# A change to a kernel

A Trainium2 kernel in Tile. Each change is traced through the code before it is run; then its result is given, and at the end why.

## The inputs

From the reference program:

~~~python
D_MODEL = 1024
BATCH = 1
SEQ = 512
DEPTH = 1
DEC_BATCH = 8
DEC_SEQ = 16
PAST_LEN = 1024
CHUNK = 64
A_GROUPS = 4
A_GDIM = 64
A_WIDTH = A_GROUPS * A_GDIM
SGU_LEN = 128
B_HEADS = 4
B_DK = 64
B_DV = 2 * B_DK
B_WIDTH = B_HEADS * B_DV
B_QK = B_HEADS * 2 * B_DK
QBLK = 128
C_HEADS = 4
C_DK = 64
C_DV = 64
C_WIDTH = C_HEADS * C_DV
CONV_W = 4
C_QKV = C_HEADS * (2 * C_DK + C_DV)
D_MIX = A_WIDTH + B_WIDTH + C_WIDTH
P_A = 2 * A_WIDTH
P_B = 2 * B_QK + B_WIDTH
P_C = C_QKV + C_WIDTH + 2 * C_HEADS
P_IN = P_A + P_B + P_C
PEER_HEADS = 8
PEER_NKEYS = 128
PEER_N = PEER_NKEYS * PEER_NKEYS
PEER_DQ = 256
PEER_TOPK = 16
PEER_BLOCK = 512
DN_ALPHA = (2 * DEPTH) ** 0.25
DN_BETA = (8 * DEPTH) ** -0.25
LN_EPS = 1e-5
kernel_name = "hybrid_stream_encoder_step"
_first_inputs = setup_inputs
_narrow_inputs = setup_inputs
~~~

The reference program's inputs, by name, type and shape:

~~~text
x_prompt: float32 [1, 512, 1024]
x_sample: float32 [8, 16, 1024]
cache_k: float32 [1, 8, 1024, 4, 128]
cache_v: float32 [1, 8, 1024, 4, 128]
state_gdn: float32 [1, 8, 4, 64, 64]
state_conv: float32 [1, 8, 3, 768]
c_prompt: float32 [1, 1024]
c_sample: float32 [8, 1024]
w_ada: float32 [1, 1024, 6144]
b_ada: float32 [1, 6144]
w_in: float32 [1, 1024, 3080]
sgu_ln_g: float32 [1, 4, 64]
sgu_ln_b: float32 [1, 4, 64]
sgu_w: float32 [1, 4, 128, 128]
sgu_b: float32 [1, 4, 128]
lam_q1: float32 [1, 64]
lam_k1: float32 [1, 64]
lam_q2: float32 [1, 64]
lam_k2: float32 [1, 64]
diff_norm_g: float32 [1, 128]
conv_w: float32 [1, 4, 768]
gdn_a_log: float32 [1, 4]
gdn_dt_bias: float32 [1, 4]
gdn_norm_g: float32 [1, 64]
w_out: float32 [1, 1024, 1024]
ln1_g: float32 [1, 1024]
ln1_b: float32 [1, 1024]
peer_wq: float32 [1, 1024, 2048]
peer_keys: float32 [1, 8, 2, 128, 128]
expert_u: float32 [1, 16384, 1024]
expert_v: float32 [1, 16384, 1024]
ln2_g: float32 [1, 1024]
ln2_b: float32 [1, 1024]
~~~

## The kernel

This version passes the check below. Parts that the changes do not touch are left out, as marked.

~~~python
import itertools
import math
from contextlib import ExitStack
import numpy as np
import concourse.bacc as bacc
import concourse.bass as bass
import concourse.tile as tile
from concourse import mybir
from concourse.bass_utils import run_bass_kernel_spmd
F32 = mybir.dt.float32
F32R = mybir.dt.float32r
BF16 = mybir.dt.bfloat16
U32 = mybir.dt.uint32
AF = mybir.ActivationFunctionType
ALU = mybir.AluOpType
AX = mybir.AxisListType
PSUM = bass.MemoryType.PSUM
DRAM = bass.MemoryType.DRAM
P = 128
D = 1024
NT = 5
NTOK = 640
NP = 512
NB = 8
TS = 16
PAST = 1024
NK = PAST + TS
ALPHA = 2.0 ** 0.25
EPS = 1e-5
LAM0 = 0.8 - 0.6 * math.exp(-0.3 * 0)
SLOPES = [2.0 ** (-2.0 * (h + 1)) for h in range(4)]
LEVELS = [1, 2, 4, 8, 16, 32]
NEG = -1e30
_C = {}
# ... lines 35 to 37 left out
    cols, parts, at = {}, [], 0
    def put(name, a):
        nonlocal at
        a = np.ascontiguousarray(a, np.float32).reshape(P, -1)
        cols[name] = (at, at + a.shape[1])
        parts.append(a)
        at += a.shape[1]
# ... lines 45 to 48 left out
    sel = np.zeros((P, 9))
# ... lines 50 to 74 left out
        same = (k // c) == (i // c)
# ... lines 76 to 85 left out
CST, COLS, NC_, NM_ = _consts()
def layout(I):
    f = lambda n: np.asarray(I[n])
    c = np.ascontiguousarray
    A = {}
# ... lines 91 to 95 left out
    same = ((r // 32)[:, None] == (i // 32)[None, :]) & ((r % TS)[:, None] == (i % 32)[None, :])
# ... lines 97 to 111 left out
    A["sgub"] = np.concatenate([bs, np.tile(bs[:TS], (NB, 1))], 1)
# ... lines 113 to 127 left out
OUTS = [
# ... lines 129 to 133 left out
]
def lanes(*gens):
    live = [[st, i, g, sc] for i, (g, st, sc) in enumerate(gens)]
    while live:
        live.sort(key=lambda r: (r[0], r[1]))
        r = live[0]
        try:
            c = next(r[2])
            r[0] += (1.0 if c is None else c) * r[3]
        except StopIteration:
            live.pop(0)
def body(tc, I, O, stop=None, dbg=None):
# ... lines 146 to 149 left out
    def T(pool, shape, tag, dt=F32, **kw):
        uid[0] += 1
        return pool.tile(list(shape), dt, tag=tag, name=f"{tag}_{uid[0]}", **kw)
    def pool(st, name, bufs=1, side="left"):
        return st.enter_context(tc.tile_pool(name=name, bufs=bufs, side=side, reuse_waits="tile"))
    def pspool(st, name):
        return st.enter_context(tc.tile_pool(name=name, bufs=1, space=PSUM, reuse_waits="tile"))
    def dump(name, ap, sl=None):
        if name in dbg:
            nc.sync.dma_start(out=dbg[name] if sl is None else dbg[name][sl], in_=ap)
    V, S, G, PE = nc.vector, nc.scalar, nc.gpsimd, nc.tensor
    def mm(out, lhsT, rhs, start=True, stop=True, **kw):
        PE.matmul(out, lhsT=lhsT, rhs=rhs, start=start, stop=stop, **kw)
    cp = pool(es, "cp")
    wk = pool(es, "wk", bufs=2)
    dp = es.enter_context(tc.tile_pool(name="dp", bufs=1, space=DRAM))
# ... lines 166 to 168 left out
    def C(name):
        a, b = COLS[name]
        return cst[:, a:b] if a < NC_ else mask[0][:, a - NC_:b - NC_]
    ident = C("ident")
    def transpose(out, in_):
        PE.transpose(out, in_, ident)
# ... lines 175 to 177 left out
        V.tensor_scalar(out=x, in0=v, scalar1=add, scalar2=None, op0=ALU.add)
        y = T(wk, [P, n], f"rqy{tag}", U32)
        V.tensor_scalar(out=y, in0=x.bitcast(U32), scalar1=1, scalar2=None, op0=ALU.logical_shift_right)
        V.tensor_scalar(out=y, in0=y, scalar1=-1.0, scalar2=1597463007.0, op0=ALU.mult, op1=ALU.add)
# ... lines 182 to 190 left out
    def ln_norm(out, x, tag):
        st = T(wk, [P, 2, 6], tag + "st")
        for h in range(2):
            V.bn_stats(out=st[:, h, :], in_=x[:, h * 512:h * 512 + 512])
        mv = T(wk, [P, 2], tag + "mv")
        V.bn_aggr(out=mv, in_=st)
        rs = T(wk, [P, 1], tag + "rs")
        rsqrt(rs, mv[:, 1:2], EPS, tag)
        V.tensor_scalar(out=out, in0=x, scalar1=mv[:, 0:1], scalar2=rs, op0=ALU.subtract, op1=ALU.mult)
    def split(raw, hi, lo, e_lo):
        S.copy(out=hi, in_=raw)
        e_lo.tensor_tensor(out=lo, in0=raw, in1=hi.bitcast(F32), op=ALU.subtract)
# ... lines 203 to 205 left out
    def tok_out(pair, t):
        return pair[0][t * P:(t + 1) * P, :] if t < 4 else pair[1]
    rw = pool(es, "rw")
# ... lines 209 to 214 left out
    def M(n):
        m_at[0] += n
        assert m_at[0] <= D
        return misc[:, m_at[0] - n:m_at[0]]
# ... lines 219 to 237 left out
    def yc(t, a, b):
        if t == 4:
            return ycs[:, a:b]
        return ya[:, t, a:b] if b <= 256 else ycp[t][:, a - 256:b - 256]
    def vtok(t, a, b):
        return vt[:, t, a:b] if t < 4 else vts.rearrange("p h d -> p (h d)")[:, a:b]
# ... lines 244 to 249 left out
    def xbuf(shape, dt=F32):
        uid[0] += 1
        t = rg.tile([P, D], F32, tag="x", name=f"x_{uid[0]}", bufs=3)
        n = int(np.prod(shape[1:]))
        v = t[0:shape[0], 0:n]
        if len(shape) == 3:
            v = v.rearrange("p (a b) -> p a b", a=shape[1])
        return v
    RAW = 8 * 264
    def load(ap):
        t = T(rg, [P, RAW], "raw", bufs=3)
        v = t[:, 0:ap.shape[1] * ap.shape[2]].rearrange("p (a b) -> p a b", a=ap.shape[1])
        nc.sync.dma_start(out=v, in_=ap)
        return v
# ... lines 264 to 284 left out
    def fbank():
        return T(pp, [P, 512], "fp", bufs=3)
# ... lines 287 to 293 left out
    def ada_mm(pm, w, r):
        for g in range(4):
            mm(pm[32 * g:32 * g + 32, :], cT[:, 4 * r + g, :], w[:, g, :], r == 0, r == 1)
# ... lines 297 to 307 left out
        S.copy(out=ms, in_=pm)
        yield
        pt = fbank()
# ... lines 311 to 316 left out
        V.tensor_scalar(out=modT[:, w4, half * 4:half * 4 + 4, :], in0=src,
                        scalar1=1.0 if which in (1, 4) else 0.0, scalar2=None, op0=ALU.add)
    def tail_off(gens):
        keep = []
        for g in gens:
            try:
                next(g)
                keep.append(g)
            except StopIteration:
                pass
        gens[:] = keep
    pend = []
    def x_tile(t):
        nc.sync.dma_start(out=xns[t], in_=I["x"][t * P:(t + 1) * P, :])
        ln_norm(xns[t], xns[t], "ln")
# ... lines 332 to 350 left out
    def split_w(raw):
        hi = T(rg, [P, RAW], "whi", F32R)
        lo = T(rg, [P, RAW], "wlo", F32R)
        n = raw.shape[1] * raw.shape[2]
        v = [x[:, 0:n].rearrange("p (a b) -> p a b", a=8) for x in (hi, lo)]
        split(raw, v[0], v[1], G)
        return v
    def unit_tok(w, t, n):
        pt = T(pp, [P, 512], "mm", bufs=4)
        r = slice(t * P, (t + 1) * P)
        k = 0
        for a, b in ((hTh, w[0]), (hTl, w[0]), (hTh, w[1])):
            for dc in range(8):
                mm(pt[:, 0:n], a[:, dc, r], b[:, dc, 0:n], k == 0, k == 23)
                k += 1
        return pt
    def unit_feat(w, c0):
        b2 = [T(pp, [P, 512], "mm", bufs=4) for _ in range(2)]
        k = 0
        for a, b in ((w[0], hTh), (w[0], hTl), (w[1], hTh)):
            for dc in range(8):
                for s in range(2):
                    mm(b2[s][:, 0:320], a[:, dc, c0:c0 + P], b[:, dc, 320 * s:320 * s + 320], k == 0, k == 23)
                k += 1
        return b2
    def f_z(pt, t, c):
        S.activation(zs[:, t, :], pt[:, 0:256], AF.Silu)
        V.tensor_copy(out=ab[:, t, :], in_=pt[:, 256:264])
        return
        yield
# ... lines 381 to 384 left out
        S.copy(out=pre[:, 3:323], in_=b2[0][:, 0:320])
        S.copy(out=pre[:, 323:515], in_=b2[1][:, 0:192])
        G.tensor_copy(out=prs[:, :, 0:3], in_=sconv[:, cc])
        S.copy(out=prs[:, :, 3:3 + TS], in_=b2[1][:, 192:320].rearrange("p (b t) -> p b t", b=NB))
        G.tensor_copy(out=tails[:, cc, 0:3], in_=pre[:, NP:NP + 3])
        G.tensor_copy(out=tails[:, cc, 3:27].rearrange("p (b t) -> p b t", b=NB), in_=prs[:, :, TS:TS + 3])
# ... lines 391 to 398 left out
        pt, pu = fbank(), fbank()
        for t in range(NT):
            transpose((pt[:, t * P:(t + 1) * P] if t < 4 else pu[:, 0:P]), cv[:, t * P:(t + 1) * P])
        V.tensor_copy(out=qkv[:, 0:4, cc * P:(cc + 1) * P], in_=pt.rearrange("p (t c) -> p t c", t=4))
        S.copy(out=qkv[:, 4, cc * P:(cc + 1) * P], in_=pu[:, 0:P])
    def f_u(pt, t, c):
        S.activation(yc(t, 0, 256), pt[:, 0:256], AF.Gelu_apprx_tanh)
        return
        yield
# ... lines 408 to 421 left out
        V.tensor_tensor(out=vg, in0=vg, in1=lng, op=ALU.mult)
        V.tensor_tensor(out=vg, in0=vg, in1=lnb, op=ALU.add)
# ... lines 424 to 434 left out
    def f_k(pt, t, c):
        kt = T(rg, [P, 256], "kt", bufs=3)
        S.copy(out=kt, in_=pt[:, 0:256])
        nc.scalar.dma_start(out=tok_out(nk_out, t)[:, 256 * c:256 * c + 256], in_=kt)
        yield
        pk = fbank()
        for h in range(2):
            transpose(pk[:, h * P:(h + 1) * P], kt[:, h * P:(h + 1) * P])
        dst = kT[:, 2 * c:2 * c + 2, t * P:(t + 1) * P] if t < 4 else kTs[:, 2 * c:2 * c + 2, :]
        V.tensor_copy(out=dst, in_=pk[:, 0:256].rearrange("p (h t) -> p h t", h=2))
    def f_v(pt, t, c):
        dst = vtok(t, 256 * c, 256 * c + 256)
        S.copy(out=dst, in_=pt[:, 0:256])
        nc.scalar.dma_start(out=tok_out(nv_out, t)[:, 256 * c:256 * c + 256], in_=dst)
        return
        yield
    def f_q(b2, h):
        S.activation(qT[:, h, 0:320], b2[0][:, 0:320], AF.Copy, scale=0.125)
        V.tensor_scalar(out=qT[:, h, 320:512], in0=b2[1][:, 0:192], scalar1=0.125, scalar2=None, op0=ALU.mult)
        V.tensor_scalar(out=qTs[:, h, :], in0=b2[1][:, 192:320], scalar1=0.125, scalar2=None, op0=ALU.mult)
        return
        yield
# ... lines 457 to 461 left out
    def fetch(i):
        if i < len(jobs):
            if jobs[i] == "ada":
                loaded[i] = [load(I["wada"][na[0], r]) for r in range(2)]
                na[0] += 1
            else:
                loaded[i] = load(I["w_z"] if jobs[i][0] == "z" else I["w_a"][jobs[i][0]])
    def prep(i):
        while i < len(jobs) and jobs[i] == "ada":
            i += 1
        if i < len(jobs) and i not in ready:
            ready[i] = split_w(loaded.pop(i))
# ... lines 474 to 479 left out
    def h_tile(t):
        hm = xbuf([P, 8, P])
        modulate(hm, xns[t], t, 0, 1, fbank)
        r = slice(t * P, (t + 1) * P)
        split(hm, hTh[:, :, r], hTl[:, :, r], V)
# ... lines 485 to 489 left out
        def bc4(ap):
            return ap.unsqueeze(1).to_broadcast([P, NT, 4])
# ... lines 492 to 494 left out
        V.tensor_tensor(out=xa, in0=ab[:, :, 0:4], in1=bc4(dtb), op=ALU.add)
        V.tensor_scalar(out=xm, in0=xa, scalar1=-1.0, scalar2=None, op0=ALU.mult)
        V.tensor_tensor(out=xm, in0=xm, in1=xa, op=ALU.max)
        S.activation(xe, xm, AF.Exp, scale=-1.0)
        V.tensor_scalar(out=xm, in0=xe, scalar1=2.0, scalar2=None, op0=ALU.add)
        V.reciprocal(out=xm, in_=xm)
        V.tensor_tensor(out=xe, in0=xe, in1=xm, op=ALU.mult)
        V.tensor_tensor(out=xm, in0=xe, in1=xe, op=ALU.mult)
        pol = T(wk, [P, NT, 4], "pol", bufs=1)
        V.tensor_scalar(out=pol, in0=xm, scalar1=1.0 / 17.0, scalar2=None, op0=ALU.mult)
        for q in (15, 13, 11, 9, 7, 5, 3):
            V.scalar_tensor_tensor(out=pol, in0=pol, scalar=1.0 / q, in1=xm, op0=ALU.add, op1=ALU.mult)
        V.scalar_tensor_tensor(out=pol, in0=pol, scalar=1.0, in1=xe, op0=ALU.add, op1=ALU.mult)
        V.tensor_scalar(out=xa, in0=xa, scalar1=0.0, scalar2=None, op0=ALU.max)
        V.scalar_tensor_tensor(out=xa, in0=pol, scalar=2.0, in1=xa, op0=ALU.mult, op1=ALU.add)
        ea = T(wk, [P, 4], "ea", bufs=1)
        S.activation(ea, alog, AF.Exp)
        V.tensor_scalar(out=ea, in0=ea, scalar1=-1.0, scalar2=None, op0=ALU.mult)
        V.tensor_tensor(out=g_all, in0=xa, in1=bc4(ea), op=ALU.mult)
        S.activation(beta, ab[:, :, 4:8], AF.Exp, scale=-1.0)
        V.tensor_scalar(out=beta, in0=beta, scalar1=1.0, scalar2=None, op0=ALU.add)
        V.reciprocal(out=beta, in_=beta)
        lq = T(wk, [P, 2, 64], "lq", bufs=1)
        V.tensor_tensor(out=lq, in0=small[:, 512:640].rearrange("p (a d) -> p a d", a=2),
                        in1=small[:, 640:768].rearrange("p (a d) -> p a d", a=2), op=ALU.mult)
        l2 = T(wk, [P, 2], "l2", bufs=1)
        V.tensor_reduce(out=l2, in_=lq, axis=AX.X, op=ALU.add)
        S.activation(l2, l2, AF.Exp)
        V.tensor_tensor(out=nlam, in0=l2[:, 1:2], in1=l2[:, 0:1], op=ALU.subtract)
        V.tensor_scalar(out=nlam, in0=nlam, scalar1=-LAM0, scalar2=None, op0=ALU.add)
        V.tensor_scalar(out=dng8, in0=dng, scalar1=1.0 - LAM0, scalar2=None, op0=ALU.mult)
# ... lines 526 to 567 left out
        pt = fbank()
        for k in range(3):
            transpose(pt[0:27, k * P:(k + 1) * P], tails[:, 3 * hf + k, :])
        V.tensor_copy(out=tl[:, hf * 384:hf * 384 + 384], in_=pt[0:27, 0:384])
# ... lines 572 to 578 left out
    ac = pool(es, "ac")
# ... lines 580 to 591 left out
    def attn_norm(pl, t, osb, sq):
        V.tensor_tensor(out=sq, in0=osb, in1=osb, op=ALU.mult)
        ss = T(wk, [P, 4], "oss")
        V.tensor_reduce(out=ss, in_=sq.rearrange("p (h d) -> p h d", h=4), axis=AX.X, op=ALU.add)
        V.tensor_scalar(out=ss, in0=ss, scalar1=1.0 / 128.0, scalar2=None, op0=ALU.mult)
        rs = T(wk, [P, 4], "ors")
        rsqrt(rs, ss, EPS, "at")
        for h in range(4):
            V.scalar_tensor_tensor(out=yc(t, 256 + h * P, 256 + (h + 1) * P), in0=osb[:, h * P:(h + 1) * P], scalar=rs[:, h:h + 1],
                                   in1=dng8, op0=ALU.mult, op1=ALU.mult)
    def attn_prompt(t, L):
        n = (t + 1) * P
        def bank():
            return T(pb, [P, 512], f"a{L}", bufs=2)
# ... lines 606 to 638 left out
    def h3(ap):
        return ap.rearrange("p (h d) -> p h d", d=64)
    def bch(ap, n=4):
        return ap.unsqueeze(2).to_broadcast([P, n, 64])
    def f4(x):
        return x.rearrange("p h i -> p (h i)")
    state_at = [0]
    def gdn(t, L):
        smp = t == 4
        A_, B_ = (C("A16"), C("B16")) if smp else (C("A64"), C("B64"))
        cm, nch = (C("cm16"), NB) if smp else (C("cm64"), 2)
        g, be = g_all[:, t, :], beta[:, t, :]
        def bank():
            return T(pb, [P, 512], f"g{L}", bufs=2)
        def W4(tag):
            return T(gp, [P, 4, P], tag + str(L))
        def W2(tag):
            return T(gp, [P, 256], tag + str(L))
        qk = qkv[:, t, 0:512]
        sq = f4(W4("S1"))
        V.tensor_tensor(out=sq, in0=qk, in1=qk, op=ALU.mult)
        ss = T(wk, [P, 8], f"gss{L}")
        V.tensor_reduce(out=ss, in_=h3(sq), axis=AX.X, op=ALU.add)
        rs = T(wk, [P, 8], f"grs{L}")
        rsqrt(rs, ss, 1e-6, f"g{L}")
        V.tensor_scalar(out=rs[:, 0:4], in0=rs[:, 0:4], scalar1=0.125, scalar2=None, op0=ALU.mult)
        V.tensor_tensor(out=h3(qk), in0=h3(qk), in1=bch(rs, 8), op=ALU.mult)
# ... lines 666 to 670 left out
        V.tensor_tensor(out=bg, in0=B_.unsqueeze(1).to_broadcast([P, 4, P]), in1=g.unsqueeze(2).to_broadcast([P, 4, P]), op=ALU.mult)
        kb = W2("h1")
        V.tensor_tensor(out=h3(kb), in0=h3(kn), in1=bch(be), op=ALU.mult)
        vb = W2("h3")
        G.tensor_tensor(out=h3(vb), in0=h3(vv), in1=bch(be), op=ALU.mult)
        yield 1
        pg = bank()
# ... lines 678 to 688 left out
        G.tensor_tensor(out=gam, in0=gam, in1=A_.unsqueeze(1).to_broadcast([P, 4, P]), op=ALU.mult)
        kbg, kd, qg = W2("h2"), W2("h4"), W2("h5")
        V.tensor_tensor(out=h3(qg), in0=h3(qn), in1=bch(egc), op=ALU.mult)
# ... lines 692 to 734 left out
        def ct_for(i):
            if i < len(levels):
                cts[i] = W4("S2" if i % 2 else "S1")
                G.tensor_tensor(out=cts[i], in0=mt, in1=C(f"L{levels[i]}").unsqueeze(1).to_broadcast([P, 4, P]), op=ALU.mult)
# ... lines 739 to 801 left out
        else:
# ... lines 803 to 821 left out
            for p in range(2):
                vms = []
                for par in range(2):
                    h = 2 * p + par
                    vm = W4("S2" if par else "S3")
                    G.tensor_tensor(out=h3(f4(vm)), in0=vn[:, h * 64:(h + 1) * 64].unsqueeze(1).to_broadcast([P, NB, 64]),
                                    in1=cm.unsqueeze(2).to_broadcast([P, NB, 64]), op=ALU.mult)
                    vms.append(vm)
                for par in range(2):
                    q = slice(64 * par, 64 * par + 64)
                    V.tensor_tensor(out=ssm[q, p], in0=ssm[q, p], in1=egl[q, :, 2 * p + par].unsqueeze(2).to_broadcast([64, NB, 64]), op=ALU.mult)
                yield 0.1
                pst = bank()
# ... lines 835 to 844 left out
        zg = W2("h3")
        G.tensor_tensor(out=h3(zg), in0=h3(zs[:, t, :]), in1=gng.unsqueeze(1).to_broadcast([P, 4, 64]), op=ALU.mult)
        sq = f4(W4("S1"))
        V.tensor_tensor(out=sq[:, 0:256], in0=o, in1=o, op=ALU.mult)
        s4 = T(wk, [P, 4], f"gos{L}")
# ... lines 850 to 856 left out
    def chain(*gens):
        for g in gens:
            yield from g
    lanes((chain(gdn(0, 0), gdn(2, 0)), 0, 1 / 55.0), (chain(gdn(4, 1), gdn(1, 1), gdn(3, 1)), 0.02, 1 / 75.0),
          (chain(attn_prompt(3, 0), attn_prompt(0, 0)), 0.05, 1 / 22.0), (chain(attn_prompt(2, 1), attn_prompt(1, 1)), 0.05, 1 / 22.0))
    for p in range(2):
# ... lines 863 to 876 left out
    dn = pool(es, "dn")
    h2h = T(dn, [P, 8, NP], "h2h", F32R)
    h2l = T(dn, [P, 8, NP], "h2l", F32R)
    h2s = T(dn, [P, D], "h2s")
    pc = pspool(es, "psc")
    def bank(tag):
        return T(pc, [P, 512], tag, bufs={"mm": 2, "sa": 3, "tp": 2, "so": 1}[tag])
    def lnp_load(pl, k, tag):
        t = T(pl, [P, D], tag, bufs=1)
        nc.scalar.dma_start(out=t, in_=I["lnp"][k:k + 1, :].partition_broadcast(P).rearrange("p a n -> p (a n)"))
        return t
    def gate_rows(pl, which, sm, tag):
        g = T(pl, [P, D], tag, bufs=1)
        for hf in range(2):
            pg = bank("tp")
            mm(pg, C(sm), gm[(which, hf)])
            S.copy(out=g[:, hf * 512:hf * 512 + 512], in_=pg)
        return g
    class Out:
        def __init__(self, st, side, name, tiles):
            self.p = pool(st, name, bufs=len(tiles), side=side)
            self.tiles = tiles
            self.rr = {}
        def rows(self):
            self.g1, self.b1 = (lnp_load(self.p, k, f"lnp{k}") for k in range(2))
        def gate(self):
            self.gt = gate_rows(self.p, 2, "selp" if self.tiles[0] < 4 else "sels", "gate1")
        def product(self, ts, tags):
            wo = []
            for cc in range(8):
                w = T(self.p, [P, D], "wo", bufs=4)
                nc.sync.dma_start(out=w, in_=I["w_out"][cc])
                wo.append(w)
            yT, xt = {}, {}
            for t in ts:
                xt[t] = T(self.p, [P, D], "xt")
                nc.sync.dma_start(out=xt[t], in_=I["x"][t * P:(t + 1) * P, :])
            for t in ts:
                yT[t] = T(self.p, [P, 8, P], "yT")
                for hf in range(2):
                    pt = bank("tp")
                    for k in range(4):
                        c0 = (4 * hf + k) * P
# ... lines 920 to 927 left out
            for t in ts:
                rr = T(self.p, [P, D], "rr")
                for hf in range(2):
                    V.tensor_tensor(out=rr[:, hf * 512:hf * 512 + 512], in0=py[t][hf],
                                    in1=self.gt[:, hf * 512:hf * 512 + 512], op=ALU.mult)
                self.rr[t] = (rr, xt[t])
            yield 6.8 * len(ts)
        def norms(self, t):
            rr, xt = self.rr[t]
            V.scalar_tensor_tensor(out=rr, in0=xt, scalar=ALPHA, in1=rr, op0=ALU.mult, op1=ALU.add)
            ln_norm(rr, rr, "ln")
            V.tensor_tensor(out=rr, in0=rr, in1=self.g1, op=ALU.mult)
            V.tensor_tensor(out=xt, in0=rr, in1=self.b1, op=ALU.add)
            nc.scalar.dma_start(out=x1d[t * P:(t + 1) * P, :], in_=xt)
            ln_norm(rr, xt, "ln")
        def feat(self, t, hm):
            modulate(hm, self.rr[t][0], t, 2, 3, lambda: bank("tp"))
    b2 = ExitStack()
    sp = pool(b2, "sp")
# ... lines 947 to 957 left out
    als = T(sp, [P, NK], "als")
    nc.scalar.dma_start(out=als, in_=I["alib"][:, 4 * NP:])
    osm = T(sp, [P, 512], "osm")
    def attn_sample():
        ck, cv = {}, {}
        def fetch_k(b):
            for h in range(4):
                ck[b, h] = T(ac, [P, PAST], "acc", bufs=4)
                nc.sync.dma_start(out=ck[b, h], in_=I["ckT"][b, h])
        def fetch_v(b):
            for c in range(4):
                cv[b, c] = T(sp, [P, 2, 512], "cv", bufs=3)
                nc.sync.dma_start(out=cv[b, c], in_=I["cv"][b, c])
            vn = T(sp, [TS, 512], "vnk")
            nc.sync.dma_start(out=vn, in_=vtok(4, 0, 512)[b * TS:(b + 1) * TS, :])
            cv[b] = vn
        def scores(b):
            pss = [bank("sa") for _ in range(3)]
            for h in range(4):
                ql = qbd[:, b, h].rearrange("p m t -> p (m t)")
# ... lines 978 to 982 left out
            for c, (a, e) in enumerate(((0, 512), (512, 1024), (1024, NK))):
                V.tensor_tensor_reduce(out=s[:, a:e], in0=pss[c][:, 0:e - a], in1=als[:, a:e], scale=1.0, scalar=NEG,
                                       op0=ALU.add, op1=ALU.max, accum_out=mx[:, c:c + 1])
            nm = T(wk, [P, 2], "nms")
# ... lines 987 to 995 left out
        def weights(s, cb):
            aT = T(sp, [P, 9, P], "aT")
            for c0 in (0, 4):
                pa = bank("sa")
                for c in range(4):
                    mm(pa[:, c * P:(c + 1) * P], s[:, (c0 + c) * P:(c0 + c + 1) * P], cb)
                S.copy(out=aT[:, c0:c0 + 4, :].rearrange("p c k -> p (c k)"), in_=pa)
            pa = bank("sa")
            mm(pa[0:TS, 0:P], s[:, PAST:NK], cb)
            S.copy(out=aT[0:TS, 8, :], in_=pa[0:TS, 0:P])
            return aT
# ... lines 1007 to 1034 left out
    def h2_tile(t):
        hm = T(oc.p, [P, 8, P], "hm", bufs=1)
        oc.feat(t, hm)
        r = slice(t * P, (t + 1) * P)
        split(hm, h2h[:, :, r], h2l[:, :, r], G)
    def c_prompt():
        yield from oc.product([0, 1], ["mm", "sa"])
        nxt = oc.product([2, 3], ["mm", "sa"])
        oc.norms(0)
        yield next(nxt)
# ... lines 1045 to 1059 left out
    def late(g, n):
        for k, c in enumerate(g):
            yield c
    lanes((c_prompt(), 0, 1.0), (gen_s, 52.0, 1.0)) if False else None
    cg = c_prompt()
    for _ in range(5):
        next(cg)
    lanes((cg, 0, 1.0), (itertools.islice(gen_s, 4), 6, 1.0))
    cx.close()
    rx.close()
# ... lines 1070 to 1073 left out
    gx = ExitStack()
    gq = pool(gx, "gq", side="right")
    scs = T(gq, [P, 16, P], "scs")
    gates = T(gq, [P, 4, P], "gates")
    i1f = T(gq, [P, 4, P], "i1f")
    i2f = T(gq, [P, 4, P], "i2f")
    iob = T(gq, [P, 16, 8], "iob", BF16)
    dx = ExitStack()
    qp = pool(dx, "qp", bufs=2, side="right")
    keysT = T(qp, [P, 16, P], "keysT", bufs=1)
    nc.sync.dma_start(out=keysT, in_=I["keysT"])
    V.tensor_copy(out=iob, in_=C("iota")[:, 0:16].unsqueeze(2).to_broadcast([P, 16, 8]))
    LOW = -3.0e38
    def top16(pl, vals, idx, src, n, tag):
        V.max(out=vals[:, 0:8], in_=src)
        V.max_index(out=idx[:, 0:8], in_max=vals[:, 0:8], in_values=src)
        rest = T(pl, [P, n], tag, bufs=2)
        V.match_replace(out=rest, in_to_replace=vals[:, 0:8], in_values=src, imm_value=LOW)
        V.max(out=vals[:, 8:16], in_=rest)
        V.max_index(out=idx[:, 8:16], in_max=vals[:, 8:16], in_values=rest)
    class Select:
        def __init__(self, pl, nt, eq):
            self.p, self.nt, self.eq = pl, nt, eq
            self.tib = T(pl, [P, nt, 2, 16, 8], "tib", BF16, bufs=1)
            self.bs = T(pl, [P, nt, 8, 16], "bs", bufs=1)
            self.bc = T(pl, [P, nt, 8, 16], "bc", U32, bufs=1)
        def half(self, k, sc):
            if k == 0:
                self.tv = T(self.p, [P, self.nt, 2, 16], "tv", bufs=2)
                self.ti = T(self.p, [P, self.nt, 2, 16], "ti", U32, bufs=2)
            for t in range(self.nt):
                top16(self.p, self.tv[:, t, k, :], self.ti[:, t, k, :], sc(t), P, "rest1")
                yield t
        def best(self, h):
            nt, tv = self.nt, self.tv
            V.tensor_copy(out=self.tib[:, :, :, :, h], in_=self.ti)
            cand = T(self.p, [P, nt, 80], "cand", bufs=1)
            for dst, a, b in ((cand[:, :, 0:16], tv[:, :, 0, 0:1].to_broadcast([P, nt, 16]), tv[:, :, 1, :]),
                              (cand[:, :, 72:80], tv[:, :, 0, 8:16], tv[:, :, 1, 0:1].to_broadcast([P, nt, 8]))):
                V.tensor_tensor(out=dst, in0=a, in1=b, op=ALU.add)
            V.tensor_tensor(out=cand[:, :, 16:72].rearrange("p t (a b) -> p t a b", a=7),
                            in0=tv[:, :, 0, 1:8].unsqueeze(3).to_broadcast([P, nt, 7, 8]),
                            in1=tv[:, :, 1, 0:8].unsqueeze(2).to_broadcast([P, nt, 7, 8]), op=ALU.add)
            for t in range(nt):
                top16(self.p, self.bs[:, t, h, :], self.bc[:, t, h, :], cand[:, t, :], 80, "rest2")
                yield t
        def decode(self, t, gate_o, i1_o, i2_o):
            bs, bc = self.bs[:, t], self.bc[:, t]
            e = T(self.p, [P, 8, 16], "e", bufs=1)
            V.tensor_tensor(out=e, in0=bs, in1=bs[:, :, 0:1].to_broadcast([P, 8, 16]), op=ALU.subtract)
            S.activation(e, e, AF.Exp)
            es_ = T(self.p, [P, 8], "es", bufs=1)
            V.tensor_reduce(out=es_, in_=e, axis=AX.X, op=ALU.add)
            V.reciprocal(out=es_, in_=es_)
            V.tensor_tensor(out=gate_o.rearrange("p (s h) -> p h s", h=8), in0=e,
                            in1=es_.unsqueeze(2).to_broadcast([P, 8, 16]), op=ALU.mult)
            ku = T(self.p, [P, 8, 16], "ku", U32, bufs=1)
            V.tensor_scalar(out=ku, in0=bc, scalar1=3, scalar2=None, op0=ALU.logical_shift_right)
            kf = T(self.p, [P, P], "kf", bufs=1)
            pf = T(self.p, [P, P], "pf", bufs=1)
            sh = lambda x: x.rearrange("p (s h) -> p h s", h=8)
            V.tensor_copy(out=sh(kf), in_=ku)
            V.tensor_copy(out=sh(pf), in_=bc)
            ab_ = T(self.p, [P, 2, P], "abk", BF16, bufs=1)
            x = T(self.p, [P, P], "xk", bufs=1)
            y = T(self.p, [P, P], "yk", bufs=1)
            V.tensor_scalar(out=x, in0=kf, scalar1=1.0, scalar2=-1.0, op0=ALU.max, op1=ALU.add)
            V.tensor_scalar(out=y, in0=pf, scalar1=-72.0, scalar2=0.0, op0=ALU.add, op1=ALU.max)
            V.tensor_tensor(out=ab_[:, 0, :], in0=x, in1=y, op=ALU.add)
            V.tensor_scalar(out=x, in0=kf, scalar1=2.0, scalar2=-8.0, op0=ALU.is_ge, op1=ALU.mult)
            V.tensor_tensor(out=x, in0=x, in1=kf, op=ALU.mult)
            V.tensor_tensor(out=x, in0=x, in1=pf, op=ALU.add)
            V.scalar_tensor_tensor(out=ab_[:, 1, :], in0=pf, scalar=72.0, in1=x, op0=ALU.is_lt, op1=ALU.mult)
            yield
            for k, dst in enumerate((i1_o, i2_o)):
                eq = self.eq()
                V.tensor_tensor(out=eq, in0=ab_[:, k, :].rearrange("p (s h) -> p s h", h=8).unsqueeze(2).to_broadcast([P, 16, 16, 8]),
                                in1=iob.unsqueeze(1).to_broadcast([P, 16, 16, 8]), op=ALU.is_equal)
                V.tensor_tensor(out=eq, in0=eq, in1=self.tib[:, t, k].unsqueeze(1).to_broadcast([P, 16, 16, 8]), op=ALU.mult)
                for n in (8, 4, 2):
                    V.tensor_tensor(out=eq[:, :, 0:n, :], in0=eq[:, :, 0:n, :], in1=eq[:, :, n:2 * n, :], op=ALU.add)
                V.tensor_tensor(out=dst.rearrange("p (s h) -> p s h", h=8), in0=eq[:, :, 0, :], in1=eq[:, :, 1, :], op=ALU.add)
                yield
    sel = Select(qp, 4, lambda: T(qp, [P, 16, 16, 8], "eq", BF16, bufs=1))
    def wq_load(j, n):
        w = T(qp, [P, 8, P], "wqr", bufs=2)
        nc.sync.dma_start(out=w, in_=I["wq"][j])
        return w
    def d_prompt():
        nextw = wq_load(0, 0)
        pend = None
        for j in range(17):
            if j < 16:
# ... lines 1167 to 1174 left out
                for a, b in ((wh, h2h), (wh, h2l), (wl, h2h)):
                    for dc in range(8):
                        mm(pp_, a[:, dc, :], b[:, dc, :], k == 0, k == 23)
                        k += 1
                qt = T(qp, [P, NP], "qt")
                S.copy(out=qt, in_=pp_)
                yield 5.1
            if pend is not None:
                jj, q0 = pend
                pt = bank("tp")
                for t in range(4):
                    mm(pt[:, t * P:(t + 1) * P], q0[:, t * P:(t + 1) * P], keysT[:, jj, :])
                sc = T(qp, [P, 4, P], "sc")
                S.copy(out=sc.rearrange("p t k -> p (t k)"), in_=pt)
                for _ in sel.half(jj % 2, lambda t: sc[:, t, :]):
                    pass
                if jj % 2:
                    for _ in sel.best(jj // 2):
                        pass
                yield 0.9
            pend = (j, qt)
    h2T = T(qp, [P, 8, P], "h2T", bufs=1)
    def c_sample():
# ... lines 1198 to 1201 left out
        yield 1.7
        yield from oc2.product([4], ["sa"])
        oc2.norms(4)
        yield 10
        oc2.feat(4, h2T)
        yield 1.7
        for hf in range(2):
            pt = bank("sa")
            for k in range(4):
                transpose(pt[:, k * P:(k + 1) * P], h2T[:, 4 * hf + k, :])
# ... lines 1212 to 1214 left out
    def tail_sample():
        yield from gen_s
        b2.close()
        yield from c_sample()
    lanes((d_prompt(), 0, 1 / 96.0), (tail_sample(), 0, 1 / 85.0))
    def d_sample():
        for j in range(16):
            w = wq_load(j, 1)
            pq = bank("sa")
            for dc in range(8):
                mm(pq[:, 0:P], w[:, dc, :], h2T[:, dc, :], dc == 0, dc == 7)
            qt = T(qp, [P, P], "qts")
            S.copy(out=qt, in_=pq[:, 0:P])
            yield 1.7
            pt = bank("sa")
            mm(pt[:, 0:P], qt, keysT[:, j, :])
            S.copy(out=scs[:, j, :], in_=pt[:, 0:P])
            yield 0.2
    def d_decode():
        for t in range(4):
            for _ in sel.decode(t, gates[:, t, :], i1f[:, t, :], i2f[:, t, :]):
                yield 7
    lanes((d_sample(), 0, 1.0), (d_decode(), 0, 1.0))
    if stop == "k":
        for k, v in (("gates", gates), ("i1f", i1f), ("i2f", i2f)):
            dump(k, v, (slice(None), slice(0, 4)))
        dump("h2T", h2T, (slice(None), slice(None), slice(512, 640)))
        dump("scs", scs)
        dx.close(); gx.close(); es.close(); return
    dx.close()
    NG = 32
    gd_ = T(dp, [NG, P, 16, 4, 32], "gdense")
    eu = pool(es, "eu")
    def u_load(n):
        w = T(eu, [P, 8, P], "ur", bufs=2)
        nc.sync.dma_start(out=w, in_=I["uT"][n])
        return w
    def u_split(w):
        hi = T(eu, [P, 8, P], "uh", F32R, bufs=2)
        lo = T(eu, [P, 8, P], "ul", F32R, bufs=2)
        split(w, hi, lo, G)
        return hi, lo
    def u_block(n, u, ga):
        pa = bank("mm")
        k = 0
        for a, b in ((u[0], h2h), (u[0], h2l), (u[1], h2h)):
            for dc in range(8):
                mm(pa, a[:, dc, :], b[:, dc, :], k == 0, k == 23)
                k += 1
        S.activation(ga, pa, AF.Gelu_apprx_tanh)
    uls, uhs, gas = {}, {}, {}
    PRE = 5
    pre = [T(ac, [P, 2, NP], "acc", bufs=4) for _ in range(3)]
    def prefill():
        uls[0] = u_load(0)
        uls[1] = u_load(1)
        uhs[0] = u_split(uls[0])
        yield 5
        for n in range(PRE):
            uls[n + 2] = u_load(n + 2)
            uhs[n + 1] = u_split(uls[n + 1])
            gas[n] = pre[n // 2][:, n % 2, :]
            u_block(n, uhs[n], gas[n])
            yield 5
    tx = ExitStack()
    tp = pool(tx, "tp", bufs=2, side="right")
    def table():
        for t in range(4):
            pt = bank("tp")
            for k, src in enumerate((i1f, i2f, gates)):
                transpose(pt[:, k * P:(k + 1) * P], src[:, t, :])
            sm = T(tp, [P, 3, P], "slots")
            S.copy(out=sm.rearrange("p k t -> p (k t)"), in_=pt[:, 0:384])
            iot = C("iota").unsqueeze(1).to_broadcast([P, 4, P])
            def slot(k, c):
                return sm[:, k, c:c + 4].unsqueeze(2).to_broadcast([P, 4, P])
            for c in range(4):
                stg = T(tp, [P, P, 32], "stg")
                for n0 in range(0, 32, 4):
                    col = 32 * c + n0
                    o1 = T(tp, [P, 4, P], "o1", bufs=4)
                    o2 = T(tp, [P, 4, P], "o2", bufs=4)
                    V.tensor_tensor(out=o1, in0=iot, in1=slot(0, col), op=ALU.is_equal)
                    G.tensor_tensor(out=o1, in0=o1, in1=slot(2, col), op=ALU.mult)
                    V.tensor_tensor(out=o2, in0=iot, in1=slot(1, col), op=ALU.is_equal)
                    pg = bank("sa")
                    for n in range(4):
                        mm(pg[:, n * P:(n + 1) * P], o2[:, n, :], o1[:, n, :])
                    S.copy(out=stg[:, :, n0:n0 + 4].rearrange("p i n -> p n i"), in_=pg.rearrange("p (n i) -> p n i", n=4))
                    yield 1
                nc.sync.dma_start(out=gd_[:, :, 4 * t + c].rearrange("g e i n -> e g (i n)"),
                                  in_=stg.rearrange("p (g i) n -> p g (i n)", g=NG))
    lanes((table(), 0, 1 / 128.0), (prefill(), 0, 1 / 31.0))
    tx.close()
    ex = ExitStack()
    ep = pool(ex, "ep", side="right")
    facc = T(rw, [P, D], "ycs")
    gs4 = T(gq, [P, 4, P], "gates")
    gs, act_s = gs4[:, 0, :], gs4[:, 1, :]
    ids = T(ep, [P, P], "ids", U32)
    V.memset(facc, 0.0)
    def gather(tab, s):
        r = T(rw, [P, D], "rows", bufs=3)
        G.indirect_dma_start(out=r, out_offset=None, in_=tab, in_offset=bass.IndirectOffsetOnAxis(ap=ids[:, s:s + 1], axis=0))
        return r
    def sample_select():
        sel = Select(ep, 1, lambda: T(ep, [P, 16, 16, 8], "vr", BF16, bufs=2))
        for h in range(8):
            for k in range(2):
                for _ in sel.half(k, lambda t: scs[:, 2 * h + k, :]):
                    yield
            for _ in sel.best(h):
                yield
        i1s, i2s = (T(gq, [P, 4, P], n)[:, 0, :] for n in ("i1f", "i2f"))
        for _ in sel.decode(0, gs, i1s, i2s):
            yield
        V.scalar_tensor_tensor(out=i1s, in0=i1s, scalar=128.0, in1=i2s, op0=ALU.mult, op1=ALU.add)
        V.tensor_copy(out=ids, in_=i1s)
    fetched = []
    nslot = [0]
    def issue(to):
        while nslot[0] < min(to, 2 * P):
            k, s = divmod(nslot[0], P)
            fetched.append((k, s, gather(I["v"] if k else I["u"], s)))
            nslot[0] += 1
    def consume():
        for k, s, r in fetched:
            if k == 0:
                V.tensor_tensor_reduce(out=r, in0=r, in1=h2s, scale=1.0, scalar=0.0, op0=ALU.mult, op1=ALU.add,
                                       accum_out=act_s[:, s:s + 1])
                if s == P - 1:
                    S.activation(act_s, act_s, AF.Gelu_apprx_tanh)
                    V.tensor_tensor(out=act_s, in0=act_s, in1=gs, op=ALU.mult)
            else:
                V.scalar_tensor_tensor(out=facc, in0=r, scalar=act_s[:, s:s + 1], in1=facc, op0=ALU.mult, op1=ALU.add)
        fetched.clear()
    def v_load(n):
        w = T(ep, [P, D], "vr", bufs=2)
        nc.sync.dma_start(out=w, in_=I["v"][n * P:(n + 1) * P, :])
        return w
    def v_split(w):
        hi = T(ep, [P, D], "vh", F32R, bufs=5)
        lo = T(ep, [P, D], "vl", F32R, bufs=5)
        split(w, hi, lo, V)
        return hi, lo
    ws, vls, vs = {}, {}, {}
    gts = {}
    def gt_load(g):
        gts[g] = T(rw, [P, 16, 4, 32], "gt")
        nc.sync.dma_start(out=gts[g], in_=gd_[g])
    def gate_block(n):
        ga = gas.pop(n)
        V.tensor_tensor(out=ga.rearrange("p (c n) -> p c n", c=16), in0=ga.rearrange("p (c n) -> p c n", c=16),
                        in1=gts[n // 4][:, :, n % 4, :], op=ALU.mult)
        wh = T(ep, [P, NP], "wh", F32R, bufs=5)
        wl = T(ep, [P, NP], "wl", F32R, bufs=5)
        split(ga, wh, wl, V)
        ws[n] = (wh, wl)
    NBLK = 128
    obanks = itertools.cycle(["sa", "tp", "sa", "tp", "sa", "so"])
    acc = []
    def out_group(g, after=None):
        first = g == 0
        if first:
            acc.extend(T(ac, [P, D], "acc", bufs=4) for _ in range(4))
        for t in range(4):
            for hf in range(2):
                po = bank(next(obanks))
                k = 0
                for n in range(4 * g, 4 * g + 4):
                    for a, b in ((0, 0), (0, 1), (1, 0)):
                        mm(po, ws[n][a][:, t * P:(t + 1) * P], vs[n][b][:, hf * 512:hf * 512 + 512], k == 0, k == 11)
                        k += 1
                dst = acc[t][:, hf * 512:hf * 512 + 512]
                if first:
                    S.copy(out=dst, in_=po)
                    continue
                if after is not None:
                    V.tensor_tensor(out=po, in0=po, in1=fin["p"][:, hf * 512:hf * 512 + 512], op=ALU.mult)
                V.tensor_tensor(out=dst, in0=dst, in1=po, op=ALU.add)
            if after is not None:
                after(t)
    gt_load(0)
    vls[0] = v_load(0)
    vls[1] = v_load(1)
    ssel = sample_select()
    S0, S1 = 16, 124
    def v_step(n):
        if n + 1 < NBLK and n + 1 not in vls:
            vls[n + 1] = v_load(n + 1)
        vs[n] = v_split(vls.pop(n))
    def u_step(n, withv=1):
        if n + 2 < NBLK:
            uls[n + 2] = u_load(n + 2)
        if n + 1 < NBLK:
            uhs[n + 1] = u_split(uls.pop(n + 1))
        if withv:
            v_step(n)
        gas[n] = T(ep, [P, NP], "ga", bufs=2)
        u_block(n, uhs.pop(n), gas[n])
    mx_ = ExitStack()
    mx_.enter_context(tc.manual_schedule())
    for n in range(4):
        gate_block(n)
        v_step(n)
    gt_load(1)
    gate_block(4)
    v_step(4)
    u_step(PRE, 0)
    out_group(0)
    gate_block(PRE)
    v_step(PRE)
    def base(t):
        f = acc[t] if t < 4 else facc
        xt = fin["x"][t % 2]
        for h in range(2):
            nc.sync.dma_start(out=xt[h], in_=x1d[t * P:(t + 1) * P, h * 512:h * 512 + 512])
        V.tensor_tensor(out=f, in0=f, in1=fin["p" if t < 4 else "s"], op=ALU.mult)
        for h in range(2):
            r = slice(h * 512, h * 512 + 512)
            V.scalar_tensor_tensor(out=f[:, r], in0=xt[h], scalar=ALPHA, in1=f[:, r], op0=ALU.mult, op1=ALU.add)
    def final_a(t):
        f = acc[t] if t < 4 else facc
        st = T(wk, [P, 2, 6], "fst")
# ... lines 1439 to 1446 left out
        for h in range(2):
            r = slice(h * 512, h * 512 + 512)
            S.activation(f[:, r], f[:, r], AF.Identity, bias=nb, scale=rs)
    def final_b(t, engines):
        f = acc[t] if t < 4 else facc
        dst = y_p.rearrange("a t d -> (a t) d")[t * P:(t + 1) * P, :] if t < 4 else y_s.rearrange("b t d -> (b t) d")
        for h, e in enumerate(engines):
            r = slice(h * 512, h * 512 + 512)
            e.tensor_tensor(out=f[:, r], in0=f[:, r], in1=fin["g"][:, r], op=ALU.mult)
            e.tensor_tensor(out=f[:, r], in0=f[:, r], in1=fin["b"][:, r], op=ALU.add)
            nc.sync.dma_start(out=dst[:, r], in_=f[:, r])
    def final(t):
        final_a(t)
        final_b(t, (G, V) if t == 3 else (G, G))
    fin = {}
    def final_rows():
        gt2 = T(gq, [P, 2, D], "scs")
        fin["p"], fin["s"] = gt2[:, 0, :], gt2[:, 1, :]
        xr = T(rw, [P, D], "rows", bufs=3)
        fin["x"] = [[xr[:, 0:512], xr[:, 512:1024]], [T(gq, [P, 512], n) for n in ("i1f", "i2f")]]
        for k, n in ((2, "g"), (3, "b")):
            fin[n] = T(rw, [P, D], "rows", bufs=3)
            nc.sync.dma_start(out=fin[n], in_=I["lnp"][k:k + 1, :].partition_broadcast(P).rearrange("p a n -> p (a n)"))
        for n, sm in (("p", "selp"), ("s", "sels")):
            for hf in range(2):
                pg = bank(next(obanks))
                mm(pg, C(sm), gm[(5, hf)])
                S.copy(out=fin[n][:, hf * 512:hf * 512 + 512], in_=pg)
    for n in range(PRE + 1, NBLK):
        consume()
        u_step(n)
        gate_block(n)
        if n < S0:
            for _ in itertools.islice(ssel, 4 if n < 12 else 1):
                pass
        if n % 4 == 0:
            out_group(n // 4 - 1)
        if n % 4 == 3 and n + 1 < NBLK:
            gt_load(n // 4 + 1)
        if n >= S0:
            issue(int(2 * P * min(1.0, (n + 1 - S0) / (S1 - S0))))
        if n == NBLK - 4:
            final_rows()
            base(4)
        if n == NBLK - 3:
            base(1)
            base(0)
        if n == NBLK - 2:
            base(3)
    base(2)
    final_a(4)
    final_b(4, (G, G))
    out_group(NG - 1, final)
    mx_.close()
    ex.close()
    gx.close()
    es.close()
def kernel(**inputs):
    A = layout(inputs)
    nc = bacc.Bacc("TRN2", target_bir_lowering=False, num_devices=1)
    arrays, I = {}, {}
    for n, a in A.items():
        arrays[f"in_{n}_dram"] = a
        I[n] = nc.dram_tensor(f"in_{n}_dram", a.shape, mybir.dt.from_np(a.dtype), kind="ExternalInput").ap()
    O = [nc.dram_tensor(f"out_{i}_dram", s, F32, kind="ExternalOutput").ap() for i, (_, s) in enumerate(OUTS)]
    with tile.TileContext(nc) as tc:
        body(tc, I, O)
    r = run_bass_kernel_spmd(nc, [arrays], core_ids=[0])
    return tuple(r.results[0][f"out_{i}_dram"] for i in range(len(OUTS)))
~~~

## The check

Each version is built for the chip and then run in the instruction-level simulator with its race detector on. The run must end, and the outputs must be finite and agree with the reference within bounds. A version can fail by a data race, a semaphore race, a deadlock, NaN or inf, wrong values, a read of memory that it has not written, or a refusal by the build. The simulator fills memory that was never written with NaN and refuses most reads of bytes that still belong to an earlier tile. Tile gives a tile its slot at its first write; tiles of one tag take their slots in the order in which the code first writes them, while other ready work may be reordered; a deadlock over slots is found when the kernel is built.

## Change 1, to the kernel above

~~~diff
--- before.py
+++ after.py
@@ -1127,6 +1127,7 @@
             V.reciprocal(out=es_, in_=es_)
             V.tensor_tensor(out=gate_o.rearrange("p (s h) -> p h s", h=8), in0=e,
                             in1=es_.unsqueeze(2).to_broadcast([P, 8, 16]), op=ALU.mult)
+            yield 0
             ku = T(self.p, [P, 8, 16], "ku", U32, bufs=1)
             V.tensor_scalar(out=ku, in0=bc, scalar1=3, scalar2=None, op0=ALU.logical_shift_right)
             kf = T(self.p, [P, P], "kf", bufs=1)
@@ -1150,6 +1151,7 @@
                 V.tensor_tensor(out=eq, in0=ab_[:, k, :].rearrange("p (s h) -> p s h", h=8).unsqueeze(2).to_broadcast([P, 16, 16, 8]),
                                 in1=iob.unsqueeze(1).to_broadcast([P, 16, 16, 8]), op=ALU.is_equal)
                 V.tensor_tensor(out=eq, in0=eq, in1=self.tib[:, t, k].unsqueeze(1).to_broadcast([P, 16, 16, 8]), op=ALU.mult)
+                yield 0
                 for n in (8, 4, 2):
                     V.tensor_tensor(out=eq[:, :, 0:n, :], in0=eq[:, :, 0:n, :], in1=eq[:, :, n:2 * n, :], op=ALU.add)
                 V.tensor_tensor(out=dst.rearrange("p (s h) -> p s h", h=8), in0=eq[:, :, 0, :], in1=eq[:, :, 1, :], op=ALU.add)
@@ -1232,8 +1234,8 @@
             yield 0.2
     def d_decode():
         for t in range(4):
-            for _ in sel.decode(t, gates[:, t, :], i1f[:, t, :], i2f[:, t, :]):
-                yield 7
+            for cost in sel.decode(t, gates[:, t, :], i1f[:, t, :], i2f[:, t, :]):
+                yield 7 if cost is None else 0
     lanes((d_sample(), 0, 1.0), (d_decode(), 0, 1.0))
     if stop == "k":
         for k, v in (("gates", gates), ("i1f", i1f), ("i2f", i2f)):
@@ -1276,35 +1278,53 @@
             gas[n] = pre[n // 2][:, n % 2, :]
             u_block(n, uhs[n], gas[n])
             yield 5
+    gts = {}
+    def gt_load(g):
+        gts[g] = T(rw, [P, 16, 4, 32], "gt")
+        nc.sync.dma_start(out=gts[g], in_=gd_[g])
     tx = ExitStack()
     tp = pool(tx, "tp", bufs=2, side="right")
+    iob8 = T(tp, [P, P, 8], "iob8", BF16, bufs=1)
+    V.tensor_copy(out=iob8, in_=C("iota").unsqueeze(2).to_broadcast([P, P, 8]))
+    POOLS = (6, 5, 6, 5)
     def table():
         for t in range(4):
             pt = bank("tp")
             for k, src in enumerate((i1f, i2f, gates)):
                 transpose(pt[:, k * P:(k + 1) * P], src[:, t, :])
-            sm = T(tp, [P, 3, P], "slots")
-            S.copy(out=sm.rearrange("p k t -> p (k t)"), in_=pt[:, 0:384])
-            iot = C("iota").unsqueeze(1).to_broadcast([P, 4, P])
-            def slot(k, c):
-                return sm[:, k, c:c + 4].unsqueeze(2).to_broadcast([P, 4, P])
+            sm = T(tp, [P, 2, P], "slots")
+            i1b = T(tp, [P, P], "i1b", BF16)
+            S.copy(out=i1b, in_=pt[:, 0:P])
+            S.copy(out=sm.rearrange("p k t -> p (k t)"), in_=pt[:, P:384])
+            iot = C("iota").unsqueeze(1).to_broadcast([P, 8, P])
+            def slot(k, c, n):
+                return sm[:, k, c:c + n].unsqueeze(2).to_broadcast([P, n, P])
             for c in range(4):
                 stg = T(tp, [P, P, 32], "stg")
-                for n0 in range(0, 32, 4):
+                for n0 in range(0, 32, 8):
                     col = 32 * c + n0
-                    o1 = T(tp, [P, 4, P], "o1", bufs=4)
-                    o2 = T(tp, [P, 4, P], "o2", bufs=4)
-                    V.tensor_tensor(out=o1, in0=iot, in1=slot(0, col), op=ALU.is_equal)
-                    G.tensor_tensor(out=o1, in0=o1, in1=slot(2, col), op=ALU.mult)
-                    V.tensor_tensor(out=o2, in0=iot, in1=slot(1, col), op=ALU.is_equal)
-                    pg = bank("sa")
-                    for n in range(4):
-                        mm(pg[:, n * P:(n + 1) * P], o2[:, n, :], o1[:, n, :])
-                    S.copy(out=stg[:, :, n0:n0 + 4].rearrange("p i n -> p n i"), in_=pg.rearrange("p (n i) -> p n i", n=4))
+                    ob = T(tp, [P, P, 8], "ob", BF16, bufs=2)
+                    o1 = T(tp, [P, 8, P], "o1", bufs=3)
+                    o2 = T(tp, [P, 8, P], "o2", bufs=3)
+                    V.tensor_tensor(out=ob, in0=iob8, in1=i1b[:, col:col + 8].unsqueeze(1).to_broadcast([P, P, 8]), op=ALU.is_equal)
+                    obn = ob.rearrange("p e n -> p n e")
+                    m = POOLS[(col // 8) % 4]
+                    G.tensor_tensor(out=o1[:, 0:m, :], in0=obn[:, 0:m, :], in1=slot(1, col, m), op=ALU.mult)
+                    for n in range(m, 8):
+                        S.activation(o1[:, n, :], obn[:, n, :], AF.Copy, scale=sm[:, 1, col + n:col + n + 1])
+                    V.tensor_tensor(out=o2, in0=iot, in1=slot(0, col, 8), op=ALU.is_equal)
+                    for q in range(0, 8, 4):
+                        pg = bank("sa")
+                        for n in range(4):
+                            mm(pg[:, n * P:(n + 1) * P], o2[:, q + n, :], o1[:, q + n, :])
+                        S.copy(out=stg[:, :, n0 + q:n0 + q + 4].rearrange("p i n -> p n i"), in_=pg.rearrange("p (n i) -> p n i", n=4))
                     yield 1
-                nc.sync.dma_start(out=gd_[:, :, 4 * t + c].rearrange("g e i n -> e g (i n)"),
-                                  in_=stg.rearrange("p (g i) n -> p g (i n)", g=NG))
-    lanes((table(), 0, 1 / 128.0), (prefill(), 0, 1 / 31.0))
+                for g0, g1 in ((0, 4), (4, NG)) if t == 3 and c == 3 else ((0, NG),):
+                    nc.sync.dma_start(out=gd_[g0:g1, :, 4 * t + c].rearrange("g e i n -> e g (i n)"),
+                                      in_=stg[:, 4 * g0:4 * g1, :].rearrange("p (g i) n -> p g (i n)", g=g1 - g0))
+                    if g1 == 4:
+                        gt_load(0)
+    lanes((table(), 0, 1 / 64.0), (prefill(), 0, 1 / 31.0))
     tx.close()
     ex = ExitStack()
     ep = pool(ex, "ep", side="right")
@@ -1325,7 +1345,7 @@
                     yield
             for _ in sel.best(h):
                 yield
-        i1s, i2s = (T(gq, [P, 4, P], n)[:, 0, :] for n in ("i1f", "i2f"))
+        i1s, i2s = (T(gq, [P, NP], n)[:, 0:P] for n in ("i1f", "i2f"))
         for _ in sel.decode(0, gs, i1s, i2s):
             yield
         V.scalar_tensor_tensor(out=i1s, in0=i1s, scalar=128.0, in1=i2s, op0=ALU.mult, op1=ALU.add)
@@ -1358,10 +1378,6 @@
         split(w, hi, lo, V)
         return hi, lo
     ws, vls, vs = {}, {}, {}
-    gts = {}
-    def gt_load(g):
-        gts[g] = T(rw, [P, 16, 4, 32], "gt")
-        nc.sync.dma_start(out=gts[g], in_=gd_[g])
     def gate_block(n):
         ga = gas.pop(n)
         V.tensor_tensor(out=ga.rearrange("p (c n) -> p c n", c=16), in0=ga.rearrange("p (c n) -> p c n", c=16),
@@ -1394,11 +1410,10 @@
                 V.tensor_tensor(out=dst, in0=dst, in1=po, op=ALU.add)
             if after is not None:
                 after(t)
-    gt_load(0)
     vls[0] = v_load(0)
     vls[1] = v_load(1)
     ssel = sample_select()
-    S0, S1 = 16, 124
+    S0, S1 = 24, 124
     def v_step(n):
         if n + 1 < NBLK and n + 1 not in vls:
             vls[n + 1] = v_load(n + 1)
@@ -1410,20 +1425,33 @@
             uhs[n + 1] = u_split(uls.pop(n + 1))
         if withv:
             v_step(n)
-        gas[n] = T(ep, [P, NP], "ga", bufs=2)
+        gas[n] = T(ep, [P, NP], "ga", bufs=2) if n > PRE + 1 else T(gq, [P, NP], ("i1f", "i2f")[n - PRE])
         u_block(n, uhs.pop(n), gas[n])
+    AHEAD = 4
+    u_step(5, 0)
+    v_step(0)
+    u_step(6, 0)
+    v_step(1)
+    v_step(2)
+    u_step(7, 0)
+    v_step(3)
+    gate_block(0)
+    gate_block(1)
+    u_step(8, 0)
+    gate_block(2)
+    gate_block(3)
+    gt_load(1)
+    v_step(4)
+    gate_block(4)
+    out_group(0)
+    for n in range(5, PRE + AHEAD):
+        v_step(n)
+        gate_block(n)
+        if n == 7:
+            gt_load(2)
+    out_group(1)
     mx_ = ExitStack()
     mx_.enter_context(tc.manual_schedule())
-    for n in range(4):
-        gate_block(n)
-        v_step(n)
-    gt_load(1)
-    gate_block(4)
-    v_step(4)
-    u_step(PRE, 0)
-    out_group(0)
-    gate_block(PRE)
-    v_step(PRE)
     def base(t):
         f = acc[t] if t < 4 else facc
         xt = fin["x"][t % 2]
@@ -1472,14 +1500,14 @@
                 pg = bank(next(obanks))
                 mm(pg, C(sm), gm[(5, hf)])
                 S.copy(out=fin[n][:, hf * 512:hf * 512 + 512], in_=pg)
-    for n in range(PRE + 1, NBLK):
+    for n in range(PRE + AHEAD, NBLK):
         consume()
         u_step(n)
         gate_block(n)
         if n < S0:
-            for _ in itertools.islice(ssel, 4 if n < 12 else 1):
+            for _ in itertools.islice(ssel, 2 if n < 20 else 3):
                 pass
-        if n % 4 == 0:
+        if n % 4 == 0 and n > 8:
             out_group(n // 4 - 1)
         if n % 4 == 3 and n + 1 < NBLK:
             gt_load(n // 4 + 1)
~~~

### Trace

**Step 1. The diff in order.**
- `decode`: `yield 0` after the `gate_o` write, and another inside the `k` loop while `eq` is live and not yet reduced.
- `d_decode`: passes a cost of 0 or 7 to `lanes`.
- `gts`/`gt_load` move up; tag `gt` in `rw`.
- `tp`: new `iob8`, `i1b`, `ob` (BF16); `slots` becomes [P,2,P]; `o1`/`o2` become [P,8,P] with bufs=3; ScalarE takes part of the gate product; two `sa` banks per trip; the last `gd_` store is split and `gt_load(0)` sits between its halves.
- `sample_select`: `i1s`, `i2s` shaped [P,NP][:,0:P].
- `S0` 16 to 24; `gas[5]`, `gas[6]` in tags `i1f`, `i2f`.
- The opening is rewritten up to block 8, outside `manual_schedule`; the loop starts at 9, and `ssel` is paced 2 or 3 per trip.

**Step 2. Do the new yields disturb the phase 1 decode?** `for cost in sel.decode(...)` gets 0 or None, and `yield 7 if cost is None else 0` hands `lanes` a number. Between yields only `d_sample` runs, and it touches `wqr`, `qts`, bank `sa` and `scs`. Tags `e`, `ku`, `abk` and `eq` belong to the decode alone there. Nothing is shared.

**Step 3. The table's operands.** Before, slot 0 was i1, 1 was i2, 2 was the gate. Now `i1b` copies `pt[:, 0:P]` (i1), and `sm` copies `pt[:, P:384]`, 256 columns, so slot 0 is i2 and slot 1 the gate. `ob[p,e,n] = (e == i1b[p,col+n])`; `obn` swaps to n,e. `o1` is this times `slot(1)`, and `o2` compares with `slot(0)`. The matmul `o2[:, q+n, :]`, `o1[:, q+n, :]` therefore still gives rows i2 and columns i1. Indices are at most 127, exact in BF16; the one-hots are 0 or 1, and the gates stay fp32 in `sm`.

**Step 4. Is all of `o1` written?** `(col // 8) % 4` equals `n0 / 8`, so m is 6, 5, 6, 5. GpSimd writes 0:m and ScalarE m:8, hence 8 rows in every trip. GpSimd reads only SBUF (`ob`, `sm`). ScalarE uses `AF.Copy` with a [P,1] scale; the Trainium skill (ScalarE activation LUTs) lets scale be a per-partition pointer operand. For q=0 the copy fills `n0..n0+3`, for q=4 `n0+4..n0+7`; four n0 values fill all 32 columns. Each `pg` has four groups of 128 columns, 512 fp32 in all, one bank, and none accumulates across matmuls.

**Step 5. Space of `tp`.** Old: 3072 + 32768 + 8192 + 8192 = 52224 B. New: `iob8` 2048, `slots` 2048, `i1b` 512, `stg` 32768, `ob` 4096, `o1` 12288, `o2` 12288, in total 66048 B. Does the growth of 13824 B fit? After `tx.close()`, `ep` opens on the same side above `gq`, with `eu` already open in both phases. Its `vr` 8192, `vh`+`vl` 40960, `wh`+`wl` 20480 and `ga` 4096 alone make 73728 B. The passing kernel fits that larger pool, so 66048 B fits.

**Step 6. The split store and `gt_load(0)`.** For t=3, c=3 the pieces are g 0:4 with `stg[:, 0:16, :]` and g 4:32 with `stg[:, 16:128, :]`; `g=g1-g0` gives i=4 both times. `gt_load(0)` reads `gd_[0]`, all 16 columns. Columns 0..14 were stored in earlier trips and column 15 by piece 0:4, emitted before. Sharing the sync queue gives no completion order (the Trainium skill, DMA page), but `gd_` is a pool tile, so the read is tracked against its writers and waits on them. Piece 4:32 does not touch `gd_[0]`. `gt_load(1)` comes after both pieces.

**Step 7. `gt`, one slot.** gt 0 serves gates 0..3, then `gt_load(1)`; gates 4..7, then `gt_load(2)` at n==7; gate 8 reads gt 2. In the loop 9, 10, 11 read gt 2, and n=11 loads gt 3. No group is skipped.

**Step 8. u blocks.** Prefill leaves `uls[6]` and `uhs[5]`. `u_step(5)` loads 7, splits 6, runs 5; steps 6, 7, 8 follow. `ur` and `uh` each hold two at once. `gas[5]` takes `i1f` and `gas[6]` takes `i2f`, after the table's last transposes have read the old tiles. `gas[7]`, `gas[8]` take the two `ga` slots. `gas[9]` needs the slot of 7, whose `gate_block(7)` is emitted earlier.

**Step 9. `acc`, `vh`, `wh`.** Before `out_group(0)` gates 0..4 have read all three `pre` tiles, so four `acc` slots become available. `vh` and `wh` hold 0..4, five slots. After `out_group(0)` blocks 5..8 take the slots of 0..3; `out_group(1)` frees 4..7; the loop adds 9..12, and `out_group(2)` at n=12 reads 8..11. With 8..12 exactly five slots are used. The last loop group is 30 at n=124, and 31 follows outside.

**Step 10. Scheduling outside `manual_schedule`.** Could reordering lock slots? In code order every slot needed has its last reader earlier, per steps 7 to 9, and each tag keeps code order. The oldest unfinished instruction can thus always proceed.

**Step 11. `vr`, two slots, shared with the sample's `eq`.** A suspension with `eq` live at a trip's end would make `v_load(n+1)` wait for a slot until `v_split(n)` has read its tile, since `v_load(n+1)` is written before `v_split(n)`. Selection yields 8 × 3 = 24. Decode yields: 25 after the gates, 26 after `ab_`, 27 with `eq` live, 28 done, 29 with `eq` live, 30 done; call 31 finishes with `ids`. Trips 9..19 make 22 calls; n=20 makes 23..25; n=21 makes 26..28; n=22 makes 29..31. The live points 27 and 29 fall inside a trip, and each trip ends with `eq` released. Closed by `2 if n < 20 else 3`.

**Step 12. `ids` and gathers.** `ids` is written in trip 22; `issue` starts at 24 (`S0`). The rate is 256/100 = 2.56, at most 3 gathers per trip, against `rows` bufs=3, and `consume()` empties them in the next trip. At n=123 the target is 256; `consume()` at n=124 precedes `final_rows()`. `i1s`/`i2s` take their tags after gates 5 and 6, and `fin["x"]` after that.

**Step 13. Weighing.** No fault was found. The riskiest new access is the sample's `eq` in `vr` across the added yield; the pacing line keeps it within one trip. Next is `gt_load(0)` between the two stores, covered by tracked dependencies on `gd_`. The remaining doubt is whether the builder takes the mixed-dtype strided operands. The forecast is that the version passes.

Verdict before the run: it passes the check (chance of passing: 87 in 100).

### Result

The version passed the check.

## Why change 1 passed

A near version deadlocked:

~~~text
DeadlockException: Deadlock detected!
Tile vr_1982_9634 (needed by I-9635, InstDMACopy from kernel.py::1371) is waiting for a slot of tag 'vr' of pool 'ep' (bufs=2); all of that tag's slots are held by vr_1948_9446, vr_1977_9623.
Tile acc_1968_9510 (needed by I-9608, InstTensorCopy from kernel.py::1404) is waiting for a slot of tag 'acc' of pool 'ac' (bufs=4); all of that tag's slots are held by acc_1545_7764, acc_1965_9507, acc_1966_9508, acc_1967_9509.
If the tiles on a line above must be live at the same time, raise bufs= for their tag or give some of them another tag.
  line 1536, in kernel: with tile.TileContext(nc) as tc:
~~~

From that version to this one:

~~~diff
--- before.py
+++ after.py
@@ -1128,4 +1128,5 @@
             V.tensor_tensor(out=gate_o.rearrange("p (s h) -> p h s", h=8), in0=e,
                             in1=es_.unsqueeze(2).to_broadcast([P, 8, 16]), op=ALU.mult)
+            yield 0
             ku = T(self.p, [P, 8, 16], "ku", U32, bufs=1)
             V.tensor_scalar(out=ku, in0=bc, scalar1=3, scalar2=None, op0=ALU.logical_shift_right)
@@ -1151,4 +1152,5 @@
                                 in1=iob.unsqueeze(1).to_broadcast([P, 16, 16, 8]), op=ALU.is_equal)
                 V.tensor_tensor(out=eq, in0=eq, in1=self.tib[:, t, k].unsqueeze(1).to_broadcast([P, 16, 16, 8]), op=ALU.mult)
+                yield 0
                 for n in (8, 4, 2):
                     V.tensor_tensor(out=eq[:, :, 0:n, :], in0=eq[:, :, 0:n, :], in1=eq[:, :, n:2 * n, :], op=ALU.add)
@@ -1233,6 +1235,6 @@
     def d_decode():
         for t in range(4):
-            for _ in sel.decode(t, gates[:, t, :], i1f[:, t, :], i2f[:, t, :]):
-                yield 7
+            for cost in sel.decode(t, gates[:, t, :], i1f[:, t, :], i2f[:, t, :]):
+                yield 7 if cost is None else 0
     lanes((d_sample(), 0, 1.0), (d_decode(), 0, 1.0))
     if stop == "k":
@@ -1426,6 +1428,4 @@
         gas[n] = T(ep, [P, NP], "ga", bufs=2) if n > PRE + 1 else T(gq, [P, NP], ("i1f", "i2f")[n - PRE])
         u_block(n, uhs.pop(n), gas[n])
-    mx_ = ExitStack()
-    mx_.enter_context(tc.manual_schedule())
     AHEAD = 4
     u_step(5, 0)
@@ -1442,6 +1442,8 @@
     gate_block(3)
     gt_load(1)
+    v_step(4)
+    gate_block(4)
     out_group(0)
-    for n in range(4, PRE + AHEAD):
+    for n in range(5, PRE + AHEAD):
         v_step(n)
         gate_block(n)
@@ -1449,4 +1451,6 @@
             gt_load(2)
     out_group(1)
+    mx_ = ExitStack()
+    mx_.enter_context(tc.manual_schedule())
     def base(t):
         f = acc[t] if t < 4 else facc
@@ -1502,5 +1506,5 @@
         gate_block(n)
         if n < S0:
-            for _ in itertools.islice(ssel, 2):
+            for _ in itertools.islice(ssel, 2 if n < 20 else 3):
                 pass
         if n % 4 == 0 and n > 8:
~~~

The place most likely to break is `out_group(0)`, whose first writes need all four `acc` slots. The three `pre` tiles share that tag. `gas[4]` lies in `pre[2]`, and `gate_block(4)` is its last reader. Here `v_step(4)` and `gate_block(4)` stand before `out_group(0)`, so every slot can come free.

In the near version `out_group(0)` came first, already inside `manual_schedule`. The message fits: `acc_1968_9510`, needed by the copy I-9608, waits while `acc_1965_9507`, `acc_1966_9508`, `acc_1967_9509` and the older `acc_1545_7764` (likely `pre[2]`) hold the slots. The releasing gate was written later. The `vr` line is likely a consequence: the ScalarE copy in the split of block 4 stands behind the blocked copy, so both `vr` slots stay held and the next `v_load` waits.

The kernel before change 1 also wrote `gate_block(4)` before `out_group(0)`, under `manual_schedule`. This version also moves `mx_` after `out_group(1)`. Whether either edit alone would suffice is not run. The rule, that a slot comes free only after its tile's last use and that inside `manual_schedule` code order then decides, comes from the code and the message.

On a chip. No chip run of this version is shown, and a pass in the simulator leaves that open.

The trace in hindsight. The forecast was right. Step 9 decided it: "gates 0..4 have read all three `pre` tiles" before `out_group(0)`, which is the ordering the near version lacked. Step 11 recounts correctly: 24 selection yields plus 6 in decode, so call 31 finishes in trip 22. Two per trip over trips 9..23 would give only 30 calls. The sums 52224, 66048 and 73728 B also hold. Step 10's argument about reordering outside `manual_schedule` rested partly on a guess about the builder; the pass settles it for this code. It also settles step 13's doubt about the mixed-dtype strided operands as far as build and simulator go.

To carry over. When blocks are reordered around an accumulator group whose tiles reuse the tag of prefilled tiles, check that the last reader of each prefilled tile is written before the group's first write, above all inside `manual_schedule`.
